# A change to a kernel

A Trainium2 kernel in raw Bass. Each change is traced through the code before it is run; then its result is given, and at the end why.

## The inputs

From the reference program:

~~~python
D_MODEL = 1024
BATCH = 1
SEQ = 512
DEPTH = 1
GRID_W = 64
CTX_LEN = 256
CTX_CHUNK = 64
N_MOD = 6
EPS = 1e-6
HG_HEADS = 8
HG_HEAD_K = 128
HG_HEAD_V = D_MODEL // HG_HEADS
HG_KEY = HG_HEADS * HG_HEAD_K
HG_VAL = HG_HEADS * HG_HEAD_V
GLA_HEADS = 4
GLA_KEY = D_MODEL // 2
GLA_VAL = D_MODEL
GLA_HEAD_K = GLA_KEY // GLA_HEADS
GLA_HEAD_V = GLA_VAL // GLA_HEADS
GLA_GATE_RANK = 16
GLA_GATE_NORMALIZER = 16.0
IN_SIZES = (HG_KEY, HG_KEY, HG_KEY, HG_VAL, HG_VAL,
            GLA_KEY, GLA_KEY, GLA_VAL, GLA_VAL, GLA_GATE_RANK, GLA_GATE_RANK,
            D_MODEL, D_MODEL)
D_IN = 3 * HG_KEY + 2 * HG_VAL + 2 * GLA_KEY + 2 * GLA_VAL + 2 * GLA_GATE_RANK + 2 * D_MODEL
PEER_HEADS = 8
PEER_N_KEYS = 128
PEER_EXPERTS = PEER_N_KEYS * PEER_N_KEYS
PEER_QUERY_DIM = 256
PEER_SUB_DIM = PEER_QUERY_DIM // 2
PEER_TOPK = 16
PEER_BLOCK = 128
DEPTH_2 = 2
N_MIXERS = 2
N_MLA = (DEPTH_2 + 1) // 2
N_SSM = DEPTH_2 // 2
MLA_HEADS = 8
QK_NOPE = 128
QK_ROPE = 64
V_DIM = 128
def setup_inputs(seed=0):
    out = dict(first_inputs(seed))
    for name, value in second_inputs(seed + 1).items():
        if name != "x":
            out[name + "_2"] = value
    return out
def setup_inputs(seed=0):
    import zlib
    import numpy as np
    out = dict(_drawn_inputs(seed))
    spreads = {}
    factors = {'ctx': 3.577,
     'c_ctx': 5.181,
     'ada_b': 3.529,
     'hgrn_norm_g': 4.296,
     'gla_gk_w': 3.053,
     'gla_gk_b': 8.0,
     'gla_norm_g': 5.169,
     'norm_ffn_g': 8.0,
     'peer_wq': 3.45,
     'peer_k1': 3.535,
     'peer_k2': 3.52,
     'peer_u': 3.854,
     'peer_v': 3.451,
     'mla_q_norm_2': 8.0,
     'mla_kv_norm_2': 8.0,
     'ssm_log_dt_2': 61.936,
     'ssm_a_re_2': 64.0,
     'ssm_a_im_2': 56.2,
     'ssm_b_re_2': 64.0,
     'ssm_b_im_2': 64.0,
     'ssm_c_re_2': 64.0,
     'ssm_c_im_2': 64.0,
     'ssm_b_glu_2': 64.0,
     'mlp_b1_2': 8.0,
     'mlp_b2_2': 6.099,
     'mod_mix_b_2': 8.0,
     'mod_ffn_b_2': 5.087,
     'ln_mix_b_2': 3.738,
     'ln_ffn_b_2': 3.894}
    for name, (base, spread) in spreads.items():
        noise = np.random.default_rng([zlib.crc32(name.encode()), seed]).standard_normal(out[name].shape)
        drawn = base * np.exp(spread * noise) if base else spread * noise
        out[name] = jnp.asarray(drawn.astype(out[name].dtype))
    for name, factor in factors.items():
        out[name] = (out[name] * factor).astype(out[name].dtype)
    return out
~~~

## The kernel

This version passes the check below. Parts that the changes do not touch are left out, as marked.

~~~python
import concourse.bass as bass
from concourse import mybir
from contextlib import ExitStack
import math
import numpy as np
F32 = mybir.dt.float32
U32 = mybir.dt.uint32
I32 = mybir.dt.int32
F32R = mybir.dt.float32r
ALU = mybir.AluOpType
ACT = mybir.ActivationFunctionType
AXX = mybir.AxisListType.X
P = 128
T = 512
TC = 256
D = 1024
KT = D // P
CH = 64
# ... lines 19 to 22 left out
HG_H, GLA_H = 8, 4
GLA_VT = 2
PEER_H, NKEY, TOPK = 8, 128, 16
TT = T // P
# ... lines 27 to 34 left out
VEC = {}
# ... lines 36 to 40 left out
MOD_TILES = 48 + 4 * 24
# ... lines 42 to 67 left out
class Phase:
    def __init__(self, nc, name):
        self.nc, self.name, self.ctx = nc, name, ExitStack()
    def __enter__(self):
        self.ctx.__enter__()
        return self
    def __exit__(self, *a):
        return self.ctx.__exit__(*a)
    def sb(self, name, shape, dt=F32):
        return self.ctx.enter_context(self.nc.sbuf_tensor(f"{self.name}_{name}", shape, dt))
    def banks(self, name, n=1):
        return self.ctx.enter_context(self.nc.psum_tensor(f"{self.name}_{name}", [P, n * 512], F32))
    def sems(self, *names):
        out = [self.nc.alloc_semaphore(f"{self.name}_{n}") for n in names]
        SPENT.extend(out)
        return out if len(out) > 1 else out[0]
    def block(self):
        return self.ctx.enter_context(self.nc.Block())
# ... lines 86 to 96 left out
    def __init__(self, nc, K, ph, d, first, tiles, R, vecs, ring=None, rows=None, prod=None):
        self.nc, self.K, self.d, self.first, self.tiles, self.vecs = nc, K, d, first, tiles, vecs
        V = len(vecs)
        self.ring = ph.sb("mod_ring", [P, R, D]) if ring is None else ring
        self.rows = ph.sb("c_rows", [P, V, D]) if rows is None else rows
        self.prod = ph.sb("mod_prod", [P, V, D]) if prod is None else prod
        self.ready = ph.sems(*[f"mod_in{i}" for i in range(R)])
# ... lines 104 to 106 left out
        for n, (row, _) in enumerate(self.vecs):
# ... lines 108 to 111 left out
        V = len(self.vecs)
# ... lines 113 to 120 left out
        V = len(self.vecs)
# ... lines 122 to 127 left out
        for u, (_, at) in enumerate(self.vecs):
# ... lines 129 to 133 left out
        V, n = len(self.vecs), self.tiles
# ... lines 135 to 137 left out
        for _, at in self.vecs:
# ... lines 139 to 142 left out
def front(nc, K, d):
    MT, BY_ROWS = 16, 6
    order = [n for pair in zip(range(BY_ROWS, 2 * BY_ROWS), range(BY_ROWS)) for n in pair] + list(range(2 * BY_ROWS, MT))
    with Phase(nc, "front") as ph:
        ring = ph.sb("ring", [P, MT, D])
# ... lines 148 to 154 left out
        rstd = ph.sb("rstd", [P, T])
# ... lines 156 to 159 left out
        ready = ph.sems(*[f"w_ready{n}" for n in range(MT)])
        c_in, vec_in, x_in0, x_in1, ctx_in, lb_in, lb_exp, sig, silu, sq_done, added, sum_done, ln_done, rstd_done, e_done, mod_done, v, g_step = ph.sems(
# ... lines 162 to 165 left out
        H = KT // 2
# ... lines 167 to 196 left out
        def _(pe):
            M = nc.tensor.matmul
            pe.wait_ge(silu, 1)
            for n in range(BY_ROWS, MT):
# ... lines 201 to 207 left out
                pe.wait_ge(ready[n], 16)
# ... lines 209 to 212 left out
        def _(act):
            A = nc.scalar.activation
            act.dma_start(K.vec[:], d["vec"]).then_inc(vec_in, 16)
# ... lines 216 to 224 left out
            def root(n):
                out, src = ((rstd[:], sums[:]), (rstd_c[:], sums_c[:, 0:TC]))[n]
                act.wait_ge(sum_done, n + 1)
                A(out, src, ACT.Ln, scale=1.0 / D, bias=EPS).then_inc(ln_done, 1)
                act.wait_ge(ln_done, n + 1)
                A(out, out, ACT.Exp, scale=-0.5).then_inc(rstd_done, 1)
            def row_sums(n):
                for u, at in enumerate((0, MOD_TILES)):
                    act.wait_ge(multiplied, 2 * n + u + 1)
                    A(prod[:, n % 2, u, :], prod[:, n % 2, u, :], ACT.Copy, accum_out=K.mod[:, at + n:at + n + 1]).then_inc(summed, 1)
# ... lines 235 to 240 left out
            for k in range(KT):
                act.wait_ge(added, max(k, 1))
                A(sq[:, k, 0:TC], K.hc[:, k, :], ACT.Square).then_inc(sq_done, 1)
# ... lines 244 to 250 left out
        def _(dve):
# ... lines 252 to 276 left out
            def multiply(n):
                dve.wait_ge(ready[n], 16)
                for u in range(2):
                    if n >= 2:
                        dve.wait_ge(summed, 2 * (n - 2) + u + 1)
                    V.tensor_tensor(prod[:, n % 2, u, :], ring[:, n, :], rows[:, u, :], ALU.mult).then_inc(multiplied, 1)
# ... lines 283 to 288 left out
            for k in range(KT):
                V.tensor_tensor(K.h[:, k, :], K.x[:, k, :], rstd[:], ALU.mult).then_inc(e_done, 1)
# ... lines 291 to 298 left out
            b, g0 = VEC["mod_b"][0], VEC["norm_mix_g"][0]
            ps = mod_ps[:, 0:2 * MT].rearrange("p (n u) -> p u n", u=2)
            for u, at in enumerate((0, MOD_TILES)):
                m, n = K.mod[:, at:at + BY_ROWS], K.mod[:, at + BY_ROWS:at + MT]
                st.do(V.tensor_tensor(m, m, K.vec[:, b:b + BY_ROWS], ALU.add))
                st.do(V.tensor_tensor(n, ps[:, u, BY_ROWS:MT], K.vec[:, b + BY_ROWS:b + MT], ALU.add))
            st.sync()
            for dst, at in ((K.gs_mix, 8), (K.gs_ctx, MOD_TILES + 8)):
                st.then(V.tensor_scalar(dst[:], K.mod[:, at:at + 8], 1.0, None, ALU.add))
# ... lines 308 to 314 stand in the diff
    WEIGHTED = [r for r in ROLES if r[0] != "z"]
    NT, NW = len(ROLES), len(WEIGHTED)
# ... lines 317 to 359 stand in the diff
        kv = pkv[:].rearrange("p (n v) -> p n v", n=NPR)
        if hg:
            po = ph.banks("o_ps")
# ... lines 363 to 377 stand in the diff
            return H * NT + ROLES.index(r)
        def weight(H, r):
            return H * NW + WEIGHTED.index(r)
        def lat(n):
            return pg[:, n % 2 * T:(n % 2 + 1) * T]
        def con(n):
# ... lines 384 to 406 stand in the diff
            def transposes(h, i, src):
                pe.wait_ge(tr_stored, h * TRS + i)
                for b in range(NB):
                    last = nc.tensor.transpose(ptr[:, b * P:(b + 1) * P], src[:, b * P:(b + 1) * P], K.ident[:])
                    if b % 2:
                        yield
                last.then_inc(tr_done, 1)
            def values(h, u):
                pe.wait_ge(stored, role(h, f"v{u}") + 1)
                yield from transposes(h, u, v_sb[:, u, :])
            def square_sums(h):
                for u in range(vt):
                    pe.wait_ge(osq_done, h * vt + u + 1)
                    if u == 0:
                        pe.wait_ge(mask_done, 2 * h + 2)
                    last = M(psc[:], K.ones[:], (osq, rstd)[u][:], start=u == 0, stop=u == vt - 1)
                    yield
                last.then_inc(sum_done, 1)
            def scores(h, dr):
                pe.wait_ge(prep_done, 2 * h + dr + 1)
# ... lines 427 to 430 left out
                src, dst = (0, CH) if dr == 0 else (CH, 0)
# ... lines 432 to 440 left out
            def kvs(h, dr):
                pe.wait_ge(tr_stored, h * TRS + vt + dr + 1)
                if dr:
                    pe.wait_ge(state_done, 2 * h + 1)
                elif h:
                    pe.wait_ge(state_done, 2 * h)
                    if lora:
                        pe.wait_ge(y_done, h * vt)
# ... lines 449 to 457 left out
            def outputs(h):
# ... lines 459 to 461 left out
                if h:
                    pe.wait_ge(y_done, h * vt)
# ... lines 464 to 523 left out
            def product(H, r, pace):
                n, m = role(H, r), weight(H, r)
                pe.wait_ge(w_lo, m + 1)
                if n >= 2:
                    pe.wait_ge(stored, n - 1)
                end = False
                for part, (out, src) in enumerate(((lat(n), hp), (con(n), hcp))[:2 if r in WITH_CTX else 1]):
                    if part and n:
                        pe.wait_ge(stored, n)
                    for k in range(KT):
                        last = parts_product(nc, out, lambda a, k: wp[:, m % 2, a, k * P:(k + 1) * P],
                                             lambda a, k: src[:, a, k, :], (k,), k == 0, k == KT - 1)
                        if not end:
                            end = next(pace, r) == r
                last.then_inc(proj_done, 1)
                while not end:
                    end = next(pace, r) == r
            def first_products():
                pe.wait_ge(w_lo, 2)
                for k in range(KT):
                    pe.wait_ge(h_lo, k + 1)
                    for m in range(2):
                        parts_product(nc, lat(m), lambda a, k: wp[:, m, a, k * P:(k + 1) * P], lambda a, k: hp[:, a, k, :], (k,), k == 0,
                                      k == KT - 1)
                for m in range(2):
                    if m:
                        pe.wait_ge(stored, 1)
                    for k in range(KT):
                        pe.wait_ge(h_lo, KT + k + 1)
                        last = parts_product(nc, con(m), lambda a, k: wp[:, m, a, k * P:(k + 1) * P], lambda a, k: hcp[:, a, k, :], (k,),
                                             k == 0, k == KT - 1)
# ... lines 555 to 562 stand in the diff
                M(lat(n), w, gr[:, 0:T], start=True, stop=True)
# ... lines 564 to 589 stand in the diff
            st = Steps(act, a)
            def high(m):
                if m < heads * NW:
                    act.wait_ge(ready[m % R], 16 * (m // R + 1))
                    A(wp[:, m % 2, 0, :], ring[m % R], ACT.Copy).then_inc(w_hi, 1)
            def store(H, r, dst, func=ACT.Copy, done=None, **kw):
                n = role(H, r)
                act.wait_ge(proj_done, n + 1)
                if r in WITH_CTX:
                    ins = A(dst[:, T:N], con(n), func, **kw)
                    if done is not None:
                        ins.then_inc(done, 1)
                A(dst[:, 0:T], lat(n), func, **kw).then_inc(stored, 1)
                if r in WEIGHTED:
                    high(weight(H, r) + 2)
            def forget(H, dr):
                if H:
                    act.wait_ge(dif_done, 2 * H - 1 + dr)
                store(H, f"f{dr}", lg[:, dr, :], ACT.Sigmoid, sig_done)
            def log_forget(H, dr):
                act.wait_ge(key_done, 2 * H + dr + 1)
                A(lg[:, dr, :], lg[:, dr, :], ACT.Ln).then_inc(ln_done, 1)
            def low_rank(H, dr):
                if H:
                    act.wait_ge(dif_done, 2 * H - 1 + dr)
                at = VEC["gk_b"][0] + dr * GLA_H + H
                store(H, f"z{dr}", lg[:, dr, :], ACT.Identity, sig_done, bias=K.vec[:, at:at + 1])
            def log_sigmoid(H, dr):
                act.wait_ge(z_min, 2 * H + dr + 1)
                st.then(A(na[:], na[:], ACT.Exp))
                A(na[:], na[:], ACT.Ln, bias=1.0).then_inc(ln_done, 1)
            def exps(H, dr):
                act.wait_ge(dif_done, 2 * H + dr + 1)
                A(e_q[:, dr, :], e_k[:, dr, :], ACT.Exp, scale=scan_scale).then_inc(z_exp, 1)
                A(e_kd[:, dr, :], e_kd[:, dr, :], ACT.Exp, scale=scan_scale)
                A(e_x[:, dr, :], e_x[:, dr, :], ACT.Exp, scale=scan_scale)
                act.wait_ge(z_exp, 2 * H + dr + 1)
                A(e_k[:, dr, :], e_k[:, dr, :], ACT.Exp, scale=-scan_scale).then_inc(exp_done, 1)
            def query_decay(h):
                act.wait_ge(dif_done, 2 * h + 2)
                if h:
                    act.wait_ge(state_done, 2 * h)
                    act.wait_ge(o_done, h * vt)
# ... lines 633 to 637 left out
            def evict_values(h, u):
                act.wait_ge(tr_done, h * TRS + u + 1)
                A(vtok[:, :, u, :], ptr[:, 0:N].rearrange("p (b v) -> p b v", b=NB), ACT.Copy).then_inc(tr_stored, 1)
            def evict_keys(h, dr):
                act.wait_ge(tr_done, h * TRS + vt + dr + 1)
                A(ktok[:, dr].rearrange("p b v -> p (b v)"), ptr[:, 0:N], ACT.Copy).then_inc(tr_stored, 1)
            def squares(h):
                for u in range(vt):
                    act.wait_ge(o_done, h * vt + u + 1)
                    if u == 0 and h:
                        act.wait_ge(y_done, h * vt)
                    A((osq, rstd)[u][:], o_ps[u][:, 0:T], ACT.Square).then_inc(osq_done, 1)
            def root(h):
                act.wait_ge(sum_done, h + 1)
                A(rstd[:], psc[:], ACT.Ln, scale=1.0 / (P * vt), bias=EPS).then_inc(sum_read, 1)
                act.wait_ge(sum_read, h + 1)
                A(rstd[:], rstd[:], ACT.Exp, scale=-0.5).then_inc(rstd_done, 1)
            def gates(h):
                act.wait_ge(stored, role(h, f"g{vt - 1}") + 1)
                if h:
                    act.wait_ge(y_done, h * vt)
                A(sgate[:], g_sb[:], ACT.Sigmoid).then_inc(sg_done, 1)
            if hg:
                high(0)
                for src, dst in ((K.h, hp), (K.hc, hcp)):
                    for k in range(KT):
                        act.wait_ge(h_full, (0 if dst is hp else KT) + k + 1)
# ... lines 665 to 678 stand in the diff
                g = it - 2 if it >= 2 else None
                if lora and H is not None:
                    low_rank(H, 0)
                    low_rank(H, 1)
                if h is not None:
                    evict_values(h, 0)
                if lora and H is not None:
                    log_sigmoid(H, 0)
                if g is not None:
                    root(g)
                if lora and H is not None:
                    log_sigmoid(H, 1)
# ... lines 691 to 698 stand in the diff
                        gates(h)
                    if H is not None:
                        forget(H, 1)
                        log_forget(H, 0)
                        log_forget(H, 1)
                        if H:
                            act.wait_ge(q_ready, H)
# ... lines 706 to 711 stand in the diff
                        exps(H, 1)
                        if H:
                            act.wait_ge(sg_ready, H)
                        store(H, "g0", g_sb[:, 0, :])
                else:
                    if H is not None:
                        if H:
                            act.wait_ge(prep_done, 2 * H)
                        store(H, "k", key[:, 0, :])
# ... lines 721 to 723 left out
                    if H is not None:
                        if H:
                            act.wait_ge(q_ready, H)
                        store(H, "q", q_sb[:], scale=P ** -0.5)
                    if h is not None:
                        evict_keys(h, 0)
                    if H is not None:
                        store(H, "v0", v_sb[:, 0, :])
                        exps(H, 0)
                    if h is not None:
                        evict_keys(h, 1)
                    if H is not None:
                        store(H, "v1", v_sb[:, 1, :])
                        exps(H, 1)
                        if H:
                            act.wait_ge(sg_ready, H)
                        for u in range(vt):
# ... lines 741 to 746 stand in the diff
            st = Steps(dve, v)
            def forget(H, dr):
                dve.wait_ge(sig_done, 2 * H + dr + 1)
                dve.wait_ge(stored, role(H, f"f{dr}") + 1)
                col = H + dr * HG_H
                st.then(V.tensor_scalar(lg[:, dr, :], lg[:, dr, :], K.oml[:, col:col + 1], K.lb[:, col:col + 1], ALU.mult, ALU.add))
                V.tensor_scalar(key[:, dr, :], lg[:, dr, :], -1.0, 1.0, ALU.mult, ALU.add).then_inc(key_done, 1)
            def low_rank(H, dr):
                dve.wait_ge(sig_done, 2 * H + dr + 1)
                dve.wait_ge(stored, role(H, f"z{dr}") + 1)
                V.scalar_tensor_tensor(out=na[:], in0=lg[:, dr, :], scalar=-1.0, in1=lg[:, dr, :], op0=ALU.mult,
                                       op1=ALU.min).then_inc(z_min, 1)
                dve.wait_ge(ln_done, 2 * H + dr + 1)
                st.then(V.scalar_tensor_tensor(out=lg[:, dr, :], in0=lg[:, dr, :], scalar=0.0, in1=na[:], op0=ALU.min, op1=ALU.subtract))
            def differences(H, dr):
                if hg:
                    dve.wait_ge(ln_done, 2 * H + dr + 1)
                if H:
                    dve.wait_ge(tr_done, (H - 1) * TRS + vt + dr + 1)
# ... lines 766 to 776 left out
                src, dst = ((0, CH), (CH, 0))[dr]
# ... lines 778 to 789 left out
            def products(H, dr):
                dve.wait_ge(exp_done, 2 * H + dr + 1)
                k = key[:, dr if hg else 0, :]
                if lora:
                    dve.wait_ge(stored, role(H, "k") + 1)
                src, dst = ((0, CH), (CH, 0))[dr]
# ... lines 796 to 801 left out
                dve.wait_ge(stored, role(H, "q") + 1)
# ... lines 803 to 805 left out
            def query_decay(h):
                dve.wait_ge(q_exp, h + 1)
                V.tensor_tensor(q_dec[:], q_dec[:], q_sb[:].unsqueeze(1).to_broadcast([P, 2, T]), ALU.mult).then_inc(q_ready, 1)
            def mask(h, dr):
                dve.wait_ge(s_done, 2 * h + dr + 1)
                V.copy_predicated(score[:, dr, :].rearrange("p (n c) -> p n c", n=NPR),
                                  K.triu[:, dr].unsqueeze(1).to_broadcast([P, NPR, PR]),
                                  psc[:].rearrange("p (n c) -> p n c", n=NPR)).then_inc(mask_done, 1)
# ... lines 814 to 825 left out
            def gates(h):
                dve.wait_ge(sg_done, h + 1)
                V.tensor_tensor(sgate[:], sgate[:], g_sb[:], ALU.mult).then_inc(sg_ready, 1)
            def finish(h):
                dve.wait_ge(rstd_done, h + 1)
                for u in range(vt):
# ... lines 832 to 835 left out
                    V.tensor_tensor(y[:, h * vt + u, :], osq[:], sgate[:, u, :], ALU.mult).then_inc(y_done, 1)
                    dve.wait_ge(y_done, h * vt + u + 1)
            if hg:
                def modulated(n):
                    src, gain, shift = ((K.h, K.gs_mix, 0), (K.hc, K.gs_ctx, MOD_TILES))[n // KT]
                    k = n % KT
                    V.tensor_scalar(src[:, k, :], src[:, k, :], gain[:, k:k + 1], K.mod[:, shift + k:shift + k + 1], ALU.mult,
                                    ALU.add).then_inc(h_full, 1)
                def first_low(m):
                    dve.wait_ge(w_hi, m + 1)
                    V.tensor_tensor(wp[:, m, 1, :], ring[m], wp[:, m, 0, :].bitcast(F32), ALU.subtract).then_inc(w_lo, 1)
                modulated(0)
                for n in range(2 * KT):
                    src, dst = ((K.h, hp), (K.hc, hcp))[n // KT]
                    k = n % KT
                    if n + 1 < 2 * KT:
                        modulated(n + 1)
                    if n < 2:
# ... lines 854 to 862 stand in the diff
                h = it - 1 if 0 < it <= heads else None
                g = it - 2 if it >= 2 else None
                if lora and H is not None:
                    low_rank(H, 0)
                if g is not None:
                    finish(g)
                if lora and H is not None:
                    low_rank(H, 1)
                if h is not None:
# ... lines 872 to 877 stand in the diff
                        gates(h)
                        states(h, 0)
                    if H is not None:
                        forget(H, 1)
                        differences(H, 0)
                    if h is not None:
                        mask(h, 1)
# ... lines 885 to 906 left out
def mix_out(nc, K, d, yp, merged, merged_lo, merged_hi, ring):
    SIG, BRANCH, WO = (0, 2 * KT), (KT, 3 * KT), 4 * KT
    TILES, BANKS, AHEAD, SPARE = 5 * KT, 6, 3, 28
    with Phase(nc, "mix_out") as ph:
        raw, ready = K.out_slots.raw, K.out_slots.ready
        R = WeightSlots.R
        wp = ph.sb("w_parts", [P, 4, 2, KT * P], F32R)
# ... lines 914 to 919 left out
        M = Modulation(nc, K, ph, d, 16, 4 * KT, 3, [(0, 16)])
        MR = 3
        (x_in, w_hi, w_lo, used, y_hi, y_lo, sig_done, gated, product_done, m_full, m_hi, m_lo, x_done, sq_done, sq_added, sum_done,
         a) = ph.sems(
# ... lines 924 to 948 left out
        def _(sp):
            K.out_slots.load_first(sp, source)
            for n in range(R, TILES):
                sp.wait_ge(w_lo, n - R + 1)
                sp.dma_start(raw[:, n % R, :], source(n)).then_inc(ready[n % R], 16)
# ... lines 954 to 960 left out
        def _(g):
            G = nc.gpsimd
            g.dma_start(M.rows[:, 0, :], d["c_rows"][0].partition_broadcast(P)).then_inc(M.rows_in, 16)
            for s in range(MR):
                g.dma_start(M.ring[:, s, :], d["w_mod"][16 + s]).then_inc(M.ready[s], 16)
            M.start_mul(g, G)
            for n in range(M.tiles):
                M.multiply(g, G, n, n % MR, 16 * (n // MR))
                if n + MR < M.tiles:
                    g.wait_ge(M.multiplied, n + 1)
                    g.dma_start(M.ring[:, n % MR, :], d["w_mod"][16 + n + MR]).then_inc(M.ready[n % MR], 16)
            st = M.finish(g, G)
            g1 = VEC["norm_ffn_g"][0]
# ... lines 974 to 1016 left out
        def _(act):
            A = nc.scalar.activation
            st = Steps(act, a)
            def high(n):
                if n >= TILES:
                    return
                act.wait_ge(ready[n % R], 16 * (n // R + 1))
                if n >= 4:
                    act.wait_ge(used, n - 3)
                A(wp[:, n % 4, 0, :], raw[:, n % R, :], ACT.Copy).then_inc(w_hi, 1)
# ... lines 1027 to 1143 left out
def parts_product(nc, out, w, x, ks, start, stop, wait=None):
    for k in ks:
        if wait is not None:
            wait(k)
        for n, (a, b) in enumerate(((0, 0), (0, 1), (1, 0))):
            last = nc.tensor.matmul(out, w(a, k), x(b, k), start=start and k == ks[0] and n == 0,
                                    stop=stop and k == ks[-1] and n == 2)
    return last
class WeightSlots:
    R = 4
    def __init__(self, nc, stack, name):
        self.raw = stack.enter_context(nc.sbuf_tensor(name, [P, self.R, KT * P], F32))
        self.ready = [nc.alloc_semaphore(f"{name}_ready{i}") for i in range(self.R)]
# ... lines 1157 to 1168 left out
class PeerRing:
    R = 4
    def __init__(self, nc, raw, d):
        self.d, self.raw = d, raw
        self.ready = [nc.alloc_semaphore(f"peer_raw_in{i}") for i in range(self.R)]
# ... lines 1174 to 1188 left out
def peer(nc, K, d, ring, hp):
    NK, G, R = TOPK, 8, PeerRing.R
# ... lines 1191 to 1199 left out
    with Phase(nc, "peer") as ph:
        ph.sb("h_parts_memory", [P, 2, KT, T], F32R)
        ph.sb("parts_gap", [P, FEW])
        wp = ph.sb("w_parts", [P, 2, 2, KT * P], F32R)
# ... lines 1204 to 1229 left out
        flat = slab[:].rearrange("p i t -> p (i t)")
# ... lines 1231 to 1235 left out
        q_sb = part(2, T).rearrange("p (s t) -> p s t", s=2)
# ... lines 1237 to 1253 left out
        MG = 3
        M = Modulation(nc, K, ph, d, 48, 4 * 24, MG, [(2, 48)],
                       ring=flat[:, 2 * quarter:2 * quarter + MG * D].rearrange("p (s t) -> p s t", s=MG),
                       rows=flat[:, 3 * quarter:3 * quarter + D].rearrange("p (s t) -> p s t", s=1),
                       prod=flat[:, 3 * quarter + D:3 * quarter + 2 * D].rearrange("p (s t) -> p s t", s=1))
        banks = ph.banks("banks", 8)
# ... lines 1260 to 1269 left out
        e_done, h_hi, h_full, h_lo = ph.sems("e_done", "h_hi", "h_full", "h_lo")
# ... lines 1271 to 1280 left out
        stored = ph.sems(*[f"act_stored{i}" for i in range(4)])
# ... lines 1282 to 1523 left out
        def _(act):
            A = nc.scalar.activation
            def high(p):
                act.wait_ge(ring.ready[p % R], 16 * (p // R + 1))
                if p >= 2:
                    act.wait_ge(used, p - 1)
                A(wp[:, p % 2, 0, :], ring.raw[:, p % R, :], ACT.Copy).then_inc(w_hi, 1)
# ... lines 1531 to 1805 left out
def ffn(nc, K, d, l, hp, out=None, S=None):
# ... lines 1807 to 1823 left out
    with Phase(nc, f"ffn{l}") as ph:
        raw, ready = K.slots.raw, K.slots.ready
        R = WeightSlots.R
        base = K.slots.loaded // R
        wp = ph.sb("w_parts", [P, 4, 2, KT * P], F32R)
# ... lines 1829 to 1834 left out
        rstd = ph.sb("rstd", [P, T])
# ... lines 1836 to 1843 left out
        (w_hi, w_lo, used, src_hi, src_lo, act_read, dve_read, hid, scaled, small, g) = ph.sems(
            "w_hi", "w_lo", "tile_used", "src_hi", "src_lo", "act_read", "dve_read", "hidden_lo", "x_scaled", "small", "g")
# ... lines 1846 to 1849 left out
        stored = ph.sems("stored")
# ... lines 1851 to 2014 left out
        def _(act):
            A = nc.scalar.activation
            st = Steps(act, a)
            def high(m):
                if m >= TILES:
                    return
                act.wait_ge(ready[m % R], 16 * (base + m // R + 1))
                if m >= 4:
                    act.wait_ge(used, m - 3)
                A(wp[:, m % 4, 0, :], raw[:, m % R, :], ACT.Copy).then_inc(w_hi, 1)
# ... lines 2025 to 2387 left out
    K.slots.ahead = not last_ln
# ... lines 2389 to 2397 left out
        st.then(V.scalar_tensor_tensor(out=ang, in0=n, scalar=-c, in1=ang, op0=ALU.mult, op1=ALU.add))
# ... lines 2399 to 2401 left out
    st.then(V.scalar_tensor_tensor(out=out, in0=n, scalar=-TWO_PI, in1=out, op0=ALU.mult, op1=ALU.add))
    st.then(V.tensor_scalar(out, out, PI_IN, -PI_IN, ALU.min, ALU.max))
QN = 192 ** -0.5
def mla(nc, K, d, hp):
    H, U, W = 8, 8 * TT, 2 * 256 + 128 + 128
    ZT = 5
    with Phase(nc, "mla") as ph:
# ... lines 2409 to 2418 left out
        rstd = ph.sb("rstd", [P, 2, T])
        latent = ph.sb("latent", [P, 3, 2, T], F32R)
        wts = ph.sb("wts", [P, 2, W])
        wp = ph.sb("w_parts", [P, 2, 2, W], F32R)
# ... lines 2423 to 2425 left out
        vt = ph.sb("vt", [P, 2, TT, P])
# ... lines 2427 to 2431 left out
        banks = ph.banks("banks", 8)
# ... lines 2433 to 2438 left out
        (wt_hi, wt_lo, p_done, q_stored, qp_stored, s_done, masked, max_done, exp_done, prob_done, t_done, t_stored, o_done, o_hi, o_stored) = ph.sems(
            "wt_hi", "wt_lo", "proj_done", "proj_stored", "qpe_stored", "score_done", "masked", "max_done", "exp_done", "prob_done",
            "trans_done", "trans_stored", "out_done", "out_hi", "out_stored")
# ... lines 2442 to 2585 left out
        def _(act):
# ... lines 2587 to 2603 left out
            def store(h, p):
                act.wait_ge(p_done, 4 * h + p + 1)
                src = piece(h, p)
# ... lines 2607 to 2760 left out
    K.slots.ahead = True
# ... lines 2762 to 2782 left out
def ssm_table_memory(nc, stack):
    def table(name, shape):
        return stack.enter_context(nc.sbuf_tensor(name, shape, F32))
# ... lines 2786 to 2795 left out
def ssm_scan(nc, K, d, S, u, g):
    with Phase(nc, "scan") as ph:
# ... lines 2798 to 2812 left out
        (zeroed, b_staged, c_staged, bt_done, bt_stored, w_done, w_read, rot_done, rotated, y_done, yb_done, g_done, v, gp) = ph.sems(
            "zeroed", "b_staged", "c_staged", "bt_done", "bt_stored", "w_done", "w_read", "rot_done", "rotated_back", "y_done",
            "yb_done", "gelu_done", "v", "g")
# ... lines 2816 to 2970 left out
        def _(dve):
# ... lines 2972 to 2985 left out
            def scan(i):
# ... lines 2987 to 3044 left out
class Consts:
    pass
def build(nc, d, out):
    SPENT.clear()
    with ExitStack() as ctx:
        K = Consts()
        K.nc = nc
        def keep(stack, name, shape, dt=F32):
            return stack.enter_context(nc.sbuf_tensor(name, shape, dt))
        with ExitStack() as alias:
            keep(alias, "x_alias", [P, KT, T])
            keep(alias, "lb_alias", [P, 16])
            merged_hi = keep(alias, "merged_hi", [P, KT, T], F32R)
        K.x = keep(ctx, "x", [P, KT, T])
        K.lb = keep(ctx, "lb", [P, 16])
        K.h = keep(ctx, "h", [P, KT, T])
        K.vec = keep(ctx, "vec", [P, NVEC])
        K.mod = keep(ctx, "modv", [P, MOD_TILES + 16])
        K.ops = keep(ctx, "ops", [P, 4, 16])
        K.gs_mix = keep(ctx, "gs_mix", [P, KT])
        K.gs_ctx = keep(ctx, "gs_ctx", [P, KT])
        K.gs_ffn = keep(ctx, "gs_ffn", [P, KT])
        K.ones = keep(ctx, "ones", [P, P])
        K.ident = keep(ctx, "ident", [P, P])
        K.oml = keep(ctx, "oml", [P, 16])
        with ExitStack() as alias:
            K.slots = WeightSlots(nc, alias, "slots")
            peer_hp = keep(alias, "peer_h_parts", [P, 2, KT, T], F32R)
        K.win_in = [nc.alloc_semaphore(f"mla_win_in{s}") for s in range(WeightSlots.R)]
        with ExitStack() as mix:
            y_hg, y_gla = K.h, K.x
# ... lines 3076 to 3092 stand in the diff
            with ExitStack() as alias:
                merged_lo = keep(alias, "merged_lo", [P, KT, T], F32R)
            merged = keep(mix, "merged", [P, KT, T])
            yp = keep(mix, "y_parts", [P, 2, KT, T], F32R)
            mix_out(nc, K, d, yp, merged, merged_lo, merged_hi, ring)
        keep(ctx, "slots_memory", [P, WeightSlots.R, KT * P])
        peer(nc, K, d, ring, peer_hp)
        recycle(nc)
        with nc.sbuf_tensor("h_parts0", [P, 2, KT, T], F32R) as hp:
            mla(nc, K, d, hp)
        with ExitStack() as tables:
            S = ssm_table_memory(nc, tables)
            keep(tables, "parts_gap", [P, 112])
            ffn(nc, K, d, 0, hp, S=S)
            ssm_scan(nc, K, d, S, K.h, K.h)
        recycle(nc)
        with nc.sbuf_tensor("h_parts1", [P, 2, KT, T], F32R) as hp:
            ffn(nc, K, d, 1, hp, out)
# ... lines 3111 to 3115 left out
def lay_out(inp):
# ... lines 3117 to 3142 left out
    hq, ff, fb, hi, hg, gq, gk, gv, gg, _, _, mh, mg = [wi[:, at[i]:at[i + 1]] for i in range(13)]
# ... lines 3144 to 3166 left out
~~~

## The check

Each version is built for the chip and then run in the instruction-level simulator with its race detector on. The run must end, and the outputs must be finite and agree with the reference within bounds. A version can fail by a data race, a semaphore race, a deadlock, NaN or inf, wrong values, a read of memory that it has not written, or a refusal by the build. The simulator fills memory that was never written with NaN and refuses most reads of bytes that still belong to an earlier tile.

## Change 1, to the kernel above

~~~diff
--- before.py
+++ after.py
@@ -308,7 +308,45 @@
                 st.then(V.tensor_tensor(dst[:], dst[:], K.vec[:, g0:g0 + KT], ALU.mult))
 PR = 2 * CH
 NPR = T // PR
-def heads_phase(nc, K, d, name, w_dram, heads, vt, gate_norm, y, scan_scale, lora=False):
+def heads_memory(ph, hg, vt):
+    N = T + TC
+    m = Consts()
+    if not hg:
+        m.ring = ph.sb("ring", [P, 3, KT * P])
+    m.wp = ph.sb("w_parts", [P, 2, 2, KT * P], F32R)
+    m.lg = ph.sb("log_gate", [P, 2, N])
+    m.key = ph.sb("key", [P, 2 if hg else 1, N])
+    m.q_sb = ph.sb("q", [P, T])
+    m.v_sb = ph.sb("v", [P, vt, N])
+    m.g_sb = ph.sb("g", [P, vt, T])
+    m.sgate = ph.sb("sgate", [P, vt, T])
+    m.cum = ph.sb("cum", [P, 2, N])
+    m.e_q = ph.sb("e_q", [P, 2, T])
+    m.e_k = ph.sb("e_k", [P, 2, T])
+    m.e_kd = ph.sb("e_kd", [P, 2, N])
+    m.e_x = ph.sb("e_x", [P, 2, T])
+    m.q_dec = ph.sb("q_dec", [P, 2, T])
+    m.e_last = ph.sb("e_last", [P, 2, NPR])
+    m.vtok = ph.sb("vtok", [P, N // P, vt, P])
+    m.ktok = ph.sb("ktok", [P, 2, N // P, P])
+    m.score = ph.sb("score", [P, 2, T])
+    if not hg:
+        with ExitStack() as alias:
+            m.wgr = alias.enter_context(ph.nc.sbuf_tensor("gla_wgr", [P, KT * 32], F32))
+            m.wgp = alias.enter_context(ph.nc.sbuf_tensor("gla_wgr_parts", [P, 2, KT * 32], F32R))
+    m.state = ph.sb("state", [P, 2, NPR, vt * P])
+    m.osq = ph.sb("osq", [P, T])
+    m.rstd = ph.sb("rstd", [P, T])
+    if not hg:
+        m.na = ph.sb("na", [P, N])
+        m.gw = ph.sb("gw", [32, 2, T])
+        m.gr = ph.sb("gr", [32, N])
+        m.ready = ph.sems(*[f"w_ready{i}" for i in range(3)])
+        m.w_hi, m.w_lo, m.proj_done = ph.sems("w_hi", "w_lo", "proj_done")
+        m.gr_in, m.gr_hi, m.gr_lo, m.gr_done, m.gr_stored, m.zeroed = ph.sems(
+            "gr_in", "gr_hi", "gr_lo", "gr_done", "gr_stored", "zeroed")
+    return m
+def heads_phase(nc, K, d, name, w_dram, heads, vt, gate_norm, y, scan_scale, lora=False, early=None, nxt=None):
     hg = not lora
     ROLES = ("f0", "f1", "q", "v0", "g0") if hg else ("z0", "z1", "k", "q", "v0", "v1", "g0", "g1")
     WITH_CTX = ("f0", "f1", "z0", "z1", "k", "v0", "v1")
@@ -317,43 +355,20 @@
     N = T + TC
     NB = N // P
     with Phase(nc, name) as ph:
+        M_ = early if early is not None else heads_memory(ph, hg, vt)
+        R = 4 if hg else 3
         if hg:
-            R = 4
             ring4 = K.x[:].rearrange("p (r a) t -> p r (a t)", r=R)
             ring = [ring4[:, s, :] for s in range(R)]
         else:
-            R = 3
-            ring_sb = ph.sb("ring", [P, R, KT * P])
-            ring = [ring_sb[:, s, :] for s in range(R)]
+            ring = [M_.ring[:, s, :] for s in range(R)]
         hp, hcp = K.hp, K.hcp
-        wp = ph.sb("w_parts", [P, 2, 2, KT * P], F32R)
-        lg = ph.sb("log_gate", [P, 2, N])
-        key = ph.sb("key", [P, 2 if hg else 1, N])
-        q_sb = ph.sb("q", [P, T])
-        v_sb = ph.sb("v", [P, vt, N])
-        g_sb = ph.sb("g", [P, vt, T])
-        sgate = ph.sb("sgate", [P, vt, T])
-        cum = ph.sb("cum", [P, 2, N])
-        e_q = ph.sb("e_q", [P, 2, T])
-        e_k = ph.sb("e_k", [P, 2, T])
-        e_kd = ph.sb("e_kd", [P, 2, N])
-        e_x = ph.sb("e_x", [P, 2, T])
-        q_dec = ph.sb("q_dec", [P, 2, T])
-        e_last = ph.sb("e_last", [P, 2, NPR])
-        vtok = ph.sb("vtok", [P, NB, vt, P])
-        ktok = ph.sb("ktok", [P, 2, NB, P])
-        score = ph.sb("score", [P, 2, T])
-        state = ph.sb("state", [P, 2, NPR, vt * P])
-        osq = ph.sb("osq", [P, T])
-        rstd = ph.sb("rstd", [P, T])
+        wp, lg, key, q_sb, v_sb, g_sb, sgate, cum = M_.wp, M_.lg, M_.key, M_.q_sb, M_.v_sb, M_.g_sb, M_.sgate, M_.cum
+        e_q, e_k, e_kd, e_x, q_dec, e_last = M_.e_q, M_.e_k, M_.e_kd, M_.e_x, M_.q_dec, M_.e_last
+        vtok, ktok, score, state, osq, rstd = M_.vtok, M_.ktok, M_.score, M_.state, M_.osq, M_.rstd
         if lora:
-            na = ph.sb("na", [P, N])
-            gw = ph.sb("gw", [32, 2, T])
-            gr = ph.sb("gr", [32, N])
-            flat = state[:].rearrange("p d n v -> p (d n v)")
-            wgr = flat[:, 0:KT * 32]
-            wgp = wp[:, 1, :, 0:KT * 32]
-        pg = ph.banks("proj_ps", 3)
+            na, gw, gr = M_.na, M_.gw, M_.gr
+        pg = K.heads_ps
         ptr = ph.banks("trans_ps", 2)
         psc = ph.banks("score_ps")
         pkv = ph.banks("kv_ps", vt)
@@ -363,15 +378,15 @@
             o_ps = [po]
         else:
             o_ps = [pkv[:, u * T:(u + 1) * T] for u in range(vt)]
-        ready = K.hg_ready if hg else ph.sems(*[f"w_ready{i}" for i in range(R)])
-        (w_hi, w_lo, proj_done, stored, sig_done, key_done, ln_done, z_min, z_exp, dif_done, exp_done, prep_done, tr_done, tr_stored,
+        ready = K.hg_ready if hg else early.ready
+        (stored, sig_done, key_done, ln_done, z_min, z_exp, dif_done, exp_done, prep_done, tr_done, tr_stored,
          s_done, mask_done, kv_done, state_done, q_exp, q_ready, o_done, osq_done, sum_done, sum_read, rstd_done, sg_done, sg_ready,
          y_done, v, a) = ph.sems(
-            "w_hi", "w_lo", "proj_done", "proj_stored", "sig_done", "key_done", "log_done", "z_min", "z_exp", "dif_done", "exp_done",
+            "proj_stored", "sig_done", "key_done", "log_done", "z_min", "z_exp", "dif_done", "exp_done",
             "prep_done", "trans_done", "trans_stored", "scores_done", "mask_done", "kv_done", "state_done", "q_exp", "q_ready", "o_done",
             "osq_done", "sum_done", "sum_read", "rstd_done", "sgate_sig", "sgate_ready", "y_done", "v", "a")
-        h_full, h_hi, h_lo, gr_in, gr_hi, gr_lo, gr_done, gr_stored, zeroed = ph.sems(
-            "h_full", "h_hi", "h_lo", "gr_in", "gr_hi", "gr_lo", "gr_done", "gr_stored", "zeroed")
+        h_full, h_hi, h_lo = ph.sems("h_full", "h_hi", "h_lo")
+        w_hi, w_lo, proj_done = (early.w_hi, early.w_lo, early.proj_done) if lora else ph.sems("w_hi", "w_lo", "proj_done")
         block = ph.block()
         TRS = vt + 2
         def role(H, r):
@@ -384,23 +399,31 @@
             return pg[:, 2 * T + n % 2 * TC:2 * T + (n % 2 + 1) * TC]
         @block.sync
         def _(sp):
-            if lora:
-                sp.wait_ge(zeroed, 1)
-                sp.dma_start(wgr.rearrange("p (k m) -> p k m", k=KT), d["w_gr"].rearrange("(k p) m -> p k m", p=P)).then_inc(gr_in, 16)
-                for dr in range(2):
-                    sp.dma_start(gw[16 * dr:16 * dr + 16, dr, :], d["gk_w"][dr]).then_inc(gr_in, 16)
-            for m in range(R if hg else 0, heads * NW):
+            for m in range(R if hg else 2, heads * NW):
                 if m >= R:
                     sp.wait_ge(w_lo, m - R + 1)
                 sp.dma_start(ring[m % R], w_dram[m]).then_inc(ready[m % R], 16)
+            if nxt is not None:
+                sp.wait_ge(nxt.zeroed, 1)
+                sp.dma_start(nxt.wgr[:].rearrange("p (k m) -> p k m", k=KT), d["w_gr"].rearrange("(k p) m -> p k m", p=P)).then_inc(nxt.gr_in, 16)
+                for dr in range(2):
+                    sp.dma_start(nxt.gw[16 * dr:16 * dr + 16, dr, :], d["gk_w"][dr]).then_inc(nxt.gr_in, 16)
+                sp.wait_ge(h_lo, 2 * KT)
+                for m in range(2):
+                    sp.dma_start(nxt.ring[:, m, :], d["w_gla"][m]).then_inc(nxt.ready[m], 16)
         @block.gpsimd
         def _(g):
-            if lora:
-                nc.gpsimd.memset(gw[:], 0.0).then_inc(zeroed, 1)
-            for m in range(2 if hg else 0, heads * NW):
+            if nxt is not None:
+                nc.gpsimd.memset(nxt.gw[:], 0.0).then_inc(nxt.zeroed, 1)
+            for m in range(2, heads * NW):
                 g.wait_ge(w_hi, m + 1)
                 nc.gpsimd.tensor_tensor(wp[:, m % 2, 1, :], ring[m % R], wp[:, m % 2, 0, :].bitcast(F32),
                                         ALU.subtract).then_inc(w_lo, 1)
+            if nxt is not None:
+                for m in range(2):
+                    g.wait_ge(nxt.w_hi, m + 1)
+                    nc.gpsimd.tensor_tensor(nxt.wp[:, m, 1, :], nxt.ring[:, m, :], nxt.wp[:, m, 0, :].bitcast(F32),
+                                            ALU.subtract).then_inc(nxt.w_lo, 1)
         @block.tensor
         def _(pe):
             M = nc.tensor.matmul
@@ -555,8 +578,6 @@
                     last.then_inc(proj_done, 1)
             def low_rank(H, dr):
                 n = role(H, f"z{dr}")
-                if H == 0 and dr == 0:
-                    pe.wait_ge(gr_stored, 1)
                 if n >= 2:
                     pe.wait_ge(stored, n - 1)
                 w = gw[:, dr, H * P:(H + 1) * P]
@@ -564,26 +585,44 @@
                 if n:
                     pe.wait_ge(stored, n)
                 M(con(n), w, gr[:, T:N], start=True, stop=True).then_inc(proj_done, 1)
-            if lora:
-                pe.wait_ge(gr_lo, 1)
+            def next_ranks():
+                pe.wait_ge(nxt.gr_lo, 1)
+                pe.wait_ge(stored, heads * NT)
                 for out, src in ((pg[0:32, 0:T], hp), (pg[0:32, 2 * T:2 * T + TC], hcp)):
-                    last = parts_product(nc, out, lambda a, k: wgp[:, a, k * 32:(k + 1) * 32], lambda a, k: src[:, a, k, :],
-                                         range(KT), True, True)
-                last.then_inc(gr_done, 1)
+                    for k in range(KT):
+                        last = parts_product(nc, out, lambda a, k: nxt.wgp[:, a, k * 32:(k + 1) * 32], lambda a, k: src[:, a, k, :],
+                                             (k,), k == 0, k == KT - 1)
+                        if k < KT - 1 or src is hp:
+                            yield
+                last.then_inc(nxt.gr_done, 1)
+            def next_gates():
+                pe.wait_ge(nxt.gr_stored, 1)
+                for dr in range(2):
+                    w = nxt.gw[:, dr, 0:P]
+                    M(lat(dr), w, nxt.gr[:, 0:T], start=True, stop=True)
+                    M(con(dr), w, nxt.gr[:, T:N], start=True, stop=True).then_inc(nxt.proj_done, 1)
             for it in range(heads + 2):
                 H = it if it < heads else None
                 h = it - 1 if 0 < it <= heads else None
                 pace = beside(it - 2 if it >= 2 else None, h)
                 if H is not None:
-                    if lora:
+                    if lora and H:
                         low_rank(H, 0)
                         low_rank(H, 1)
                     if hg and H == 0:
                         first_products()
                     for r in WEIGHTED[2 if hg and H == 0 else 0:]:
                         product(H, r, pace)
-                for _ in pace:
+                fill = next_ranks() if nxt is not None and it == heads else iter(())
+                begun = False
+                for r in pace:
+                    begun = begun or r == "f0"
+                    if begun:
+                        next(fill, None)
+                for _ in fill:
                     pass
+                if nxt is not None and it == heads + 1:
+                    next_gates()
         @block.scalar
         def _(act):
             A = nc.scalar.activation
@@ -665,14 +704,11 @@
                         A(dst[:, 0, k, :], src[:, k, :], ACT.Copy).then_inc(h_hi, 1)
                         if k == 0 and dst is hp:
                             high(1)
-            else:
-                high(0)
-                act.wait_ge(gr_in, 48)
-                A(wgp[:, 0, :], wgr, ACT.Copy).then_inc(gr_hi, 1)
-                act.wait_ge(gr_done, 1)
-                A(gr[:, T:N], pg[0:32, 2 * T:2 * T + TC], ACT.Copy)
-                A(gr[:, 0:T], pg[0:32, 0:T], ACT.Copy).then_inc(gr_stored, 1)
-                high(1)
+            def next_high(m):
+                act.wait_ge(nxt.ready[m], 16)
+                act.wait_ge(stored, heads * NT)
+                act.wait_ge(dif_done, 2 * heads)
+                A(nxt.wp[:, m, 0, :], nxt.ring[:, m, :], ACT.Copy).then_inc(nxt.w_hi, 1)
             for it in range(heads + 2):
                 H = it if it < heads else None
                 h = it - 1 if 0 < it <= heads else None
@@ -691,8 +727,13 @@
                 if h is not None:
                     query_decay(h)
                 if hg:
+                    if h == heads - 1:
+                        act.wait_ge(nxt.gr_in, 48)
+                        A(nxt.wgp[:, 0, :], nxt.wgr[:], ACT.Copy).then_inc(nxt.gr_hi, 1)
                     if h is not None:
                         evict_keys(h, 0)
+                    if h == heads - 1:
+                        next_high(0)
                     if H is not None:
                         forget(H, 0)
                     if h is not None:
@@ -706,6 +747,8 @@
                         store(H, "q", q_sb[:], scale=P ** -0.5)
                     if h is not None:
                         evict_keys(h, 1)
+                    if h == heads - 1:
+                        next_high(1)
                     if H is not None:
                         exps(H, 0)
                         store(H, "v0", v_sb[:, 0, :])
@@ -741,6 +784,10 @@
                             store(H, f"g{u}", g_sb[:, u, :])
                 if h is not None:
                     squares(h)
+                if hg and h == heads - 1:
+                    act.wait_ge(nxt.gr_done, 1)
+                    A(nxt.gr[:, T:N], pg[0:32, 2 * T:2 * T + TC], ACT.Copy)
+                    A(nxt.gr[:, 0:T], pg[0:32, 0:T], ACT.Copy).then_inc(nxt.gr_stored, 1)
         @block.vector
         def _(dve):
             V = nc.vector
@@ -854,9 +901,6 @@
                         first_low(n)
                     dve.wait_ge(h_hi, n + 1)
                     V.tensor_tensor(dst[:, 1, k, :], src[:, k, :], dst[:, 0, k, :].bitcast(F32), ALU.subtract).then_inc(h_lo, 1)
-            else:
-                dve.wait_ge(gr_hi, 1)
-                V.tensor_tensor(wgp[:, 1, :], wgr, wgp[:, 0, :].bitcast(F32), ALU.subtract).then_inc(gr_lo, 1)
             st.then(V.memset(score[:], 0.0))
             for it in range(heads + 2):
                 H = it if it < heads else None
@@ -872,6 +916,9 @@
                     query_decay(h)
                     mask(h, 0)
                 if hg:
+                    if h == heads - 1:
+                        dve.wait_ge(nxt.gr_hi, 1)
+                        V.tensor_tensor(nxt.wgp[:, 1, :], nxt.wgr[:], nxt.wgp[:, 0, :].bitcast(F32), ALU.subtract).then_inc(nxt.gr_lo, 1)
                     if H is not None:
                         forget(H, 0)
                     if h is not None:
@@ -3076,17 +3123,20 @@
             K.hp = keep(mix, "h_parts", [P, 2, KT, T], F32R)
             with ExitStack() as scan:
                 K.hcp = keep(scan, "hc_parts", [P, 2, KT, TC], F32R)
+                K.heads_ps = scan.enter_context(nc.psum_tensor("heads_proj_ps", [P, 3 * T], F32))
                 K.segf = keep(scan, "segf", [P, T + TC])
                 K.triu = keep(scan, "triu", [P, 2, PR], U32)
                 g0, g1 = VEC["hgrn_norm_g"][0], VEC["gla_norm_g"][0]
+                with Phase(nc, "gla") as alias:
+                    early = heads_memory(alias, False, GLA_VT)
                 with ExitStack() as first:
                     K.hc = keep(first, "hc", [P, KT, TC])
                     K.tri = keep(first, "tri", [P, 2, PR])
                     K.hg_ready = [nc.alloc_semaphore(f"hgrn_w_ready{m}") for m in range(4)]
                     SPENT.extend(K.hg_ready)
                     front(nc, K, d)
-                    heads_phase(nc, K, d, "hgrn", d["w_hg"], HG_H, 1, K.vec[:, g0:g0 + 1], y_hg, 1.0)
-                heads_phase(nc, K, d, "gla", d["w_gla"], GLA_H, GLA_VT, K.vec[:, g1:g1 + 2], y_gla, 1.0 / 16.0, True)
+                    heads_phase(nc, K, d, "hgrn", d["w_hg"], HG_H, 1, K.vec[:, g0:g0 + 1], y_hg, 1.0, nxt=early)
+                heads_phase(nc, K, d, "gla", d["w_gla"], GLA_H, GLA_VT, K.vec[:, g1:g1 + 2], y_gla, 1.0 / 16.0, True, early)
             recycle(nc)
             ring = PeerRing(nc, K.slots.raw, d)
             K.out_slots = WeightSlots(nc, mix, "out_slots")
~~~

### Trace

1. Hunks in order.
 - `heads_memory`: collects the SBUF tensors of a heads phase. For gla it adds `wgr`/`wgp` laid under `state`, and the sems `ready`, `w_hi`, `w_lo`, `proj_done`, `gr_*`, `zeroed`.
 - `heads_phase` head: uses `M_`; `pg` becomes `K.heads_ps`; sems are split.
 - SP and Pool: gla loads start at m=2; hgrn loads `nxt.wgr`, `nxt.gw`, `nxt.ring` slots 0 and 1, and Pool makes two low parts.
 - PE: `next_ranks` and `next_gates` replace gla's opening, and gla skips `low_rank` for H=0.
 - ACT: `next_high`, the `wgp` high part and the `gr` copies move into hgrn. DVE: the `wgp` low part moves.
 - build: `heads_ps` is allocated before `front`; `early` is laid out in a closed Phase.

2. Names. The first sem tuple has 27 variables and 27 strings. The gla names made in the alias (`gla_w_hi`, `gla_proj_done`, ...) are not made again, since the lora branch takes `early.*`. In hgrn `early` is None, but `early.ready` and `early.w_hi` sit in untaken branches. `Consts` is defined before `build` runs. Nothing is refused here.

3. Does early gla memory collide with live hgrn memory? Bytes per partition from the common base:
 - hgrn: hc 0–8192, tri 8192–9216, wp 9216–25600, lg 25600–31744, key to 37888, and so on to score 85024–89120, state to 93216, osq to 95264, rstd to 97312.
 - gla: ring 0–12288, wp 12288–28672, lg 28672–34816, ..., score to 99360, state 99360–107552 (wgr 99360–100384, wgp 100384–102432), osq, rstd to 111648, na to 114720, gw 114720–118816, gr to 121888.
 
 So `wgr`, `wgp`, `gw` and `gr` lie above 97312 and touch nothing of hgrn. Ring slots 0 and 1 cover hc exactly, and `wp` covers hgrn's wp and lg[0]. gla's total is what its own phase used before, from the same base.

4. Ring slots 0 and 1 over hc. SP runs `sp.wait_ge(h_lo, 2 * KT)`, 16. The sixteen `h_lo` increments follow `modulated(n)` and `dve.wait_ge(h_hi, n + 1)`, so ACT's reads and DVE's last read of hc precede it. Slot 2, over tri and wp, is loaded only inside gla (`range(2, ...)`). This overlap is ordered.

5. `nxt.wp` over hgrn's wp and lg. `next_high(m)` waits `stored` 8*5=40 and `dif_done` 16. The last store waited for `proj_done` 40, which PE's last read of wp increments, and PE had waited for Pool's low part. High parts land at 12288–16384 and 20480–24576, inside old wp. Pool's low parts land at 16384–20480 and 24576–28672; the second takes lg[0] at 25600–28672. Is lg read after `dif_done`? `forget(H, 0)` overwrites lg[0] after `dif_done` 2H-1, so the passing code relies on that increment closing the reads; the lines inside `differences` are left out. Pool follows `nxt.w_hi`, hence both waits.

6. Sem counts across phases. `nxt.gr_in`: three DMAs, 48, and ACT waits 48, the full count. `ready[0]` and `ready[1]` reach 16 in hgrn and `ready[2]` in gla with m=2. m=3 waits `w_lo` 1 and refills slot 0, giving 32, which `high(3)` expects (16*(3//3+1)). `w_hi` and `w_lo` reach 2 in hgrn; gla's Pool begins at m=2 with `w_hi` 3, and ACT's first `high` is m=2 from the store of weight 0. `proj_done` reaches 2 from `next_gates`; gla's ACT waits 1 and 2 for z0 and z1, and product k (n=2) next makes it 3. All consistent.

7. PSUM. hgrn: 3+2+1+1+1=8 banks; gla: 3+2+1+2=8. `front` has 5 left; its allocations are left out, though the printed names suggest about three. `next_ranks` writes banks 0 and 2 after `stored` 40, so ACT no longer reads them. Its `start` is k==0, `stop` k==7, per bank, so each chain has one opener. ACT copies after `gr_done`, and PE rewrites only after `gr_stored`. `next_gates` puts con(0) and con(1) in bank 2, each one matmul with start; the second clears bits, not data, as the Trainium skill's PSUM page states, and nothing accumulates later. No reader runs between them: ACT reads them in gla.

8. First write before read: `gw` is memset (`zeroed`), then DMAed, then read by PE after `gr_stored`, which ACT raises after `gr_in` 48. `gr` is written whole (T:N and 0:T). `wgp[1]` comes from DVE after `gr_hi`. Later gla reads of `gr` for H=1..3 follow on PE, which waited for `gr_stored`. gla's `state` then overwrites wgp in a later block, after PE's reads and `gr_done`.

9. Can the PE hang in `next_ranks`? At it=8 its first step waits `gr_lo`. DVE reaches that after `finish(6)`, `query_decay(7)` and `mask(7, 0)`; ACT raises `gr_hi` after `root(6)`, `evict_values(7, 0)` and `query_decay(7)`. So PE must already have issued `square_sums(6)`, the value transposes of head 7 and `scores(7, 0)`. The guard is `begun = begun or r == "f0"`: fill starts only once `pace` yields the f0 mark. `product` runs pace until that mark, so it ends the work beside f0. What `beside` places before it is in left-out lines. The printed lines do not contradict it: both score and square sums share `psc`, and ACT and DVE take these pieces at the head of an iteration, before `forget(H, 0)`. This is the unproved spot.

10. Other waits: ACT's `gr_done` follows `squares(7)`; PE drains pace and fill, with no need of `gr_stored` until it=9. `next_high` waits on DMAs that SP issues after m=39, whose `w_lo` 36 is long met. The last step of the fill has no yield before `gr_done`, and `for _ in fill` would finish it if pace ended first. No cycle appears.

11. Weighing: overlaps, counts, banks and first writes close on printed lines, but for the left-out lines noted in steps 5 and 7. The riskiest new access is Pool's low part over lg[0], closed by `act.wait_ge(dif_done, 2 * heads)`; the remaining doubt is the PE's `gr_lo` wait against the unseen order in `beside`. The forecast is that the version passes.

Verdict before the run: it passes the check (chance of passing: 78 in 100).

### Result

The version passed the check. It also gave the right result on a Trainium2 chip.

## Why change 1 passed

A near version read memory that it had not written, or went out of bounds:

~~~text
RuntimeError: Attempt to read data for psum tensor gla_proj_ps (id: 9) accessed memory that's potentially conflicting with
  - hgrn_proj_ps (line 79, 
~~~

From that version to this one:

~~~diff
--- before.py
+++ after.py
@@ -369,5 +369,5 @@
         if lora:
             na, gw, gr = M_.na, M_.gw, M_.gr
-        pg = ph.banks("proj_ps", 3)
+        pg = K.heads_ps
         ptr = ph.banks("trans_ps", 2)
         psc = ph.banks("score_ps")
@@ -3124,4 +3124,5 @@
             with ExitStack() as scan:
                 K.hcp = keep(scan, "hc_parts", [P, 2, KT, TC], F32R)
+                K.heads_ps = scan.enter_context(nc.psum_tensor("heads_proj_ps", [P, 3 * T], F32))
                 K.segf = keep(scan, "segf", [P, T + TC])
                 K.triu = keep(scan, "triu", [P, 2, PR], U32)
~~~

The place most exposed is the projection PSUM carried from one block to the next. In hgrn, `next_gates` runs `M(lat(dr), w, nxt.gr[:, 0:T], ...)` and the matching `con(dr)`. In gla, `low_rank` runs on the PE only under `if lora and H:`, so for head 0 ACT's `store(H, f"z{dr}", ...)` reads banks that hgrn's matmuls filled.

`pg = K.heads_ps` keeps this right. The tensor is entered once on `scan`, before `front`, so both phases write and read one tensor that stays allocated.

The near version had `pg = ph.banks("proj_ps", 3)`, which gives each phase its own tensor. hgrn would write `hgrn_proj_ps`, and gla would read `gla_proj_ps`, to which gla itself had written nothing for head 0. The message names those two tensors. The refused read is likely ACT's store of z0; the message shown does not give the instruction. The deciding rule comes from the task's check and the message: most reads of bytes still belonging to an earlier tensor are refused, and the message shows that this one was. Whether the near version would go wrong on the chip was not run.

The SBUF hand-over also uses one object for writer and reader: hgrn writes through `nxt.wp`, `nxt.gr` and `nxt.ring`, the very objects that gla takes from `early`. Unlike `K.heads_ps`, they do not stay allocated: the `Phase(nc, "gla") as alias` that made them closes before `front`.

The trace in hindsight. The forecast was right. Step 3 is loose in one place: gla's `wp` starts at byte 12288, so it covers hgrn's wp (9216–25600) only from there on. The recounts hold: 27 semaphores, 97312 and 121888 bytes, 8 banks in each phase, `stored` 40, `w_lo` 36.

Step 7 came closest to the deciding point. It says ACT reads the `next_gates` results in gla, but closes on bank use and start flags; it does not say that writer and reader must share one tensor. Step 8 checks first writes for `gw`, `gr` and `wgp` and omits the projection banks.

Step 9 rested on the left-out `beside`, step 5 on left-out lines of `differences`, and step 7 on the left-out bank allocations of `front`. The pass settles all three for the checker; the chip run gave the right result.

To carry over. When a change makes one phase compute PSUM results that the next phase reads, check that both use one tensor allocated in a scope enclosing both phases; a tensor allocated anew per phase is refused by the simulator at the read.
